# Ordering of background instructions behind the foreground matmul stream in a gated pool/convolution/MLP block kernel

A Trainium2 kernel in Tile, reviewed for correctness before it was run.

## The reference

~~~python
import jax, jax.numpy as jnp
from jax import lax
import numpy as np
D_MODEL = 1024
BATCH = 1
SEQ = 2048
DEPTH = 1
CHUNK = 64
POOL_WIDTH = D_MODEL // 2
POOL_GROUPS = 4
POOL_GROUP_DIM = POOL_WIDTH // POOL_GROUPS
POOL_WINDOWS = (2, 4, 8, 16)
CONV_WIDTH = D_MODEL // 2
CONV_K = 31
D_FF = 4 * D_MODEL
IN_COLS = POOL_WIDTH + 2 * CONV_WIDTH + 2 * D_MODEL
EPS = 1e-6
kernel_name = "hybrid_pool_conformer_conv_gated_block"
def rmsnorm(x, g):
    xf = x.astype(jnp.float32)
    y = xf * lax.rsqrt(jnp.mean(xf * xf, axis=-1, keepdims=True) + EPS)
    return (y * g.astype(jnp.float32)).astype(x.dtype)
def layernorm(x, g, b):
    xf = x.astype(jnp.float32)
    mu = jnp.mean(xf, axis=-1, keepdims=True)
    var = jnp.mean(jnp.square(xf - mu), axis=-1, keepdims=True)
    y = (xf - mu) * lax.rsqrt(var + EPS)
    return (y * g.astype(jnp.float32) + b.astype(jnp.float32)).astype(x.dtype)
def trailing_mean_minus_self(u, window):
    uf = u.astype(jnp.float32)
    c = jnp.cumsum(uf, axis=1)
    c_prev = jnp.pad(c, ((0, 0), (window, 0), (0, 0)))[:, : u.shape[1], :]
    count = jnp.minimum(jnp.arange(1, u.shape[1] + 1, dtype=jnp.float32), float(window))
    mean = (c - c_prev) / count[None, :, None]
    return (mean - uf).astype(u.dtype)
def pool_mixer(u, pool_w, pool_scale, w_pool_out):
    groups = jnp.split(u, POOL_GROUPS, axis=-1)
    pooled = jnp.stack([trailing_mean_minus_self(g, w) for g, w in zip(groups, POOL_WINDOWS)], axis=2)
    mixed = jnp.einsum('bsgc,gcd->bsgd', pooled, pool_w)
    mixed = mixed.reshape(u.shape) * pool_scale
    return mixed @ w_pool_out
def conformer_conv(glu_in, conv_w, conv_b, ln_g, ln_b, w_conv_out):
    a, gate = jnp.split(glu_in, 2, axis=-1)
    v = a * jax.nn.sigmoid(gate)
    rhs = conv_w.astype(v.dtype)[:, None, :]
    v = lax.conv_general_dilated(v, rhs, window_strides=(1,), padding=[(CONV_K - 1, 0)],
                                 dimension_numbers=('NWC', 'WIO', 'NWC'),
                                 feature_group_count=CONV_WIDTH) + conv_b
    v = layernorm(v, ln_g, ln_b)
    v = jax.nn.silu(v)
    return v @ w_conv_out
def setup_inputs(seed: int = 0) -> dict:
    key = jax.random.key(seed)
    ks = jax.random.split(key, 20)
    L, D = DEPTH, D_MODEL
    nrm = lambda k, shape, fan_in: jax.random.normal(k, shape, jnp.float32) * (fan_in ** -0.5)
    gain = lambda k, shape: 1.0 + 0.05 * jax.random.normal(k, shape, jnp.float32)
    return {
        "x": jax.random.normal(ks[0], (BATCH, SEQ, D), jnp.float32),
        "norm_mix_pre": gain(ks[1], (L, D)),
        "w_in": nrm(ks[2], (L, D, IN_COLS), D),
        "pool_w": nrm(ks[3], (L, POOL_GROUPS, POOL_GROUP_DIM, POOL_GROUP_DIM), POOL_GROUP_DIM),
        "pool_scale": gain(ks[4], (L, POOL_WIDTH)),
        "w_pool_out": nrm(ks[5], (L, POOL_WIDTH, D), POOL_WIDTH),
        "conv_w": nrm(ks[6], (L, CONV_K, CONV_WIDTH), CONV_K),
        "conv_b": 0.02 * jax.random.normal(ks[7], (L, CONV_WIDTH), jnp.float32),
        "conv_ln_g": gain(ks[8], (L, CONV_WIDTH)),
        "conv_ln_b": 0.02 * jax.random.normal(ks[9], (L, CONV_WIDTH), jnp.float32),
        "w_conv_out": nrm(ks[10], (L, CONV_WIDTH, D), CONV_WIDTH),
        "w_o": nrm(ks[11], (L, D, D), D),
        "norm_mix_post": gain(ks[12], (L, D)),
        "norm_mlp_pre": gain(ks[13], (L, D)),
        "w_up": nrm(ks[14], (L, D, D_FF), D),
        "w_down": nrm(ks[15], (L, D_FF, D), D_FF),
        "norm_mlp_post": gain(ks[16], (L, D)),
    }
def reference(x, norm_mix_pre, w_in, pool_w, pool_scale, w_pool_out, conv_w, conv_b,
              conv_ln_g, conv_ln_b, w_conv_out, w_o, norm_mix_post, norm_mlp_pre,
              w_up, w_down, norm_mlp_post):
    for l in range(DEPTH):
        h = rmsnorm(x, norm_mix_pre[l])
        proj = h @ w_in[l]
        u_pool, u_glu, g_a, g_b = jnp.split(
            proj, [POOL_WIDTH, POOL_WIDTH + 2 * CONV_WIDTH, POOL_WIDTH + 2 * CONV_WIDTH + D_MODEL], axis=-1)
        branch_a = pool_mixer(u_pool, pool_w[l], pool_scale[l], w_pool_out[l])
        branch_b = conformer_conv(u_glu, conv_w[l], conv_b[l], conv_ln_g[l], conv_ln_b[l], w_conv_out[l])
        merged = jax.nn.sigmoid(g_a) * branch_a + jax.nn.sigmoid(g_b) * branch_b
        x = x + rmsnorm(merged @ w_o[l], norm_mix_post[l])
        h = rmsnorm(x, norm_mlp_pre[l])
        f = jnp.square(jax.nn.relu(h @ w_up[l])) @ w_down[l]
        x = x + rmsnorm(f, norm_mlp_post[l])
    return x
_drawn_inputs = setup_inputs
def setup_inputs(seed=0):
    import zlib
    import numpy as np
    out = dict(_drawn_inputs(seed))
    spreads = {}
    factors = {'conv_b': 3.583, 'conv_ln_b': 6.818}
    for name, (base, spread) in spreads.items():
        noise = np.random.default_rng([zlib.crc32(name.encode()), seed]).standard_normal(out[name].shape)
        drawn = base * np.exp(spread * noise) if base else spread * noise
        out[name] = __import__('jax').numpy.asarray(drawn.astype(out[name].dtype))
    for name, factor in factors.items():
        out[name] = (out[name] * factor).astype(out[name].dtype)
    return out
~~~

## The kernel before

This version deadlocked:

~~~text
DeadlockException: Deadlock detected!
Tile ws_895_3386 (needed by I-3387, InstTensorTensor from kernel.py::92) is waiting for a slot of tag 'ws' of pool 'pws' (bufs=2); all of that tag's slots are held by ws_873_3259, ws_874_3261.
Tile wr_922_3517 (needed by I-3518, InstDMACopy from kernel.py::96) is waiting for a slot of tag 'wr' of pool 'pwr' (bufs=5); all of that tag's slots are held by wr_860_3201, wr_864_3208, wr_872_3257, wr_904_3428, wr_905_3430.
Tile v_850_3158 (needed by I-3159, InstDMACopy from kernel.py::96) is waiting for a slot of tag 'v' of pool 'pv' (bufs=2); all of that tag's slots are held by v_691_2242, v_832_3012.
If the tiles on a line above must be live at the same time, raise bufs= for their tag or give some of them another tag.
  line 963, in kernel: with tile.TileContext(nc) as tc:
~~~

~~~python
from contextlib import ExitStack, contextmanager
import concourse.bass as bass
import concourse.tile as tile
from concourse import mybir
from concourse._compat import with_exitstack
from concourse.masks import make_identity
F32 = mybir.dt.float32
F32R = mybir.dt.float32r
I32 = mybir.dt.int32
AF = mybir.ActivationFunctionType
ALU = mybir.AluOpType
NOSYNC = mybir.DependencyInfo(mybir.DependencyClass.NoSync, mybir.DependencyReason.SCHED_ONLY)
P = 128
D = 1024
SEQ = 2048
T = 512
TB = 1024
NB = SEQ // TB
DC = D // P
CPS = DC // 2
CW = 512
CC = CW // P
TAPS = 31
DFF = 4096
SLABS = DFF // D
WINDOWS = (2, 4, 8, 16)
HALO = 16
EPS = 1e-6
AHEAD = 260
URGENT = 1500
SQ = 2.0**-24
MAGIC = float(0x5F3759DF)
C_PRE = 0
C_PSC = 8
C_CB = 12
C_LG = 16
C_LB = 20
C_POST = 24
C_MPRE = 32
C_MPOST = 40
C_CNT = 48
C_CW = C_CNT + 4 * HALO
NCONST = C_CW + CC * TAPS
GLU, POOL, GA, GB = (((4, 2), (5, 3)), ((0, 1),), ((6, 8), (7, 9)), ((10, 12), (11, 13)))
IN_OCTS = GLU + POOL + GA + GB
ORDER = (7, 1, 2, 6, 4, 5, 3)
def f32(ap):
    return ap.bitcast(F32)
@with_exitstack
def block_kernel(
    ctx: ExitStack,
    tc: tile.TileContext,
    xt: bass.AP,
    w_in: bass.AP,
    w_pool: bass.AP,
    w_po: bass.AP,
    w_co: bass.AP,
    w_o: bass.AP,
    w_up: bass.AP,
    w_down: bass.AP,
    params: bass.AP,
    out: bass.AP,
):
    nc = tc.nc
    def pool(name, bufs, stack=ctx, **kw):
        return stack.enter_context(tc.tile_pool(name=name, bufs=bufs, **kw))
    PS = dict(space=bass.MemoryType.PSUM)
    p_const = pool("const", 1)
    p_dram = pool("dram", 1, space=bass.MemoryType.DRAM)
    p_sm = pool("psm", 4)
    p_wr = pool("pwr", 5)
    p_ws = pool("pws", 2)
    p_wh = pool("pwh", 3)
    p_wl = pool("pwl", 3)
    ps_mm = pool("psmm", 3, **PS)
    ps_rb = pool("psrb", 2, **PS)
    seq = [0]
    def nm(s):
        seq[0] += 1
        return f"{s}_{seq[0]}"
    def mk(pl, tag, dt=F32, shape=(P, TB)):
        return pl.tile(list(shape), dt, tag=tag, name=nm(tag))
    def dram(tag, shape=(P, TB), dt=F32):
        return p_dram.tile(list(shape), dt, tag=nm(tag), name=nm(tag))
    def two(ap):
        return ap.rearrange("p (c t) -> p c t", c=2)
    def per_token(ap):
        return ap.unsqueeze(1).to_broadcast([P, 2, T])
    def add(o, a, b):
        return nc.vector.tensor_tensor(o, a, b, op=ALU.add)
    def sub(o, a, b):
        return nc.vector.tensor_tensor(o, a, b, op=ALU.subtract)
    def mul(o, a, b):
        return nc.vector.tensor_tensor(o, a, b, op=ALU.mult)
    def load(o, src):
        return nc.sync.dma_start(o, src)
    marks = {}
    def mark(i):
        marks[i.ins.engine] = i.ins
        return i
    @contextmanager
    def behind():
        traced = nc.cur_bb.bb.instructions
        last, at = traced[-1], dict(marks)
        yield
        start = next(k for k in reversed(range(len(traced))) if traced[k] is last) + 1
        for i in traced[start:]:
            if i.engine in at:
                tc.add_manual_dep(i, at[i.engine].name, NOSYNC, reason="background")
    cst = p_const.tile([P, NCONST], F32, tag="cst", name="cst")
    load(cst, params)
    ident = p_const.tile([P, P], F32, tag="ident", name="ident")
    make_identity(nc, ident)
    ones = p_const.tile([P, P], F32R, tag="ones", name="ones")
    nc.gpsimd.memset(f32(ones), 1.0)
    inv_d = p_const.tile([P, 1], F32, tag="invd", name="inv_d")
    nc.gpsimd.memset(inv_d, 1.0 / D)
    inv_c = p_const.tile([P, 1], F32, tag="invc", name="inv_c")
    nc.gpsimd.memset(inv_c, 1.0 / CW)
    mean_c = p_const.tile([P, P], F32R, tag="meanc", name="mean_c")
    nc.gpsimd.memset(f32(mean_c), 1.0 / CW)
    zero = p_const.tile([P, TAPS - 1], F32, tag="zero", name="zero")
    nc.gpsimd.memset(zero, 0.0)
    vd = [dram("vd", (P, TAPS - 1 + SEQ)) for _ in range(CC)]
    ud = [dram("ud", (P, HALO + SEQ)) for _ in range(CC)]
    def clear_halos():
        for c in range(CC):
            load(vd[c][:, : TAPS - 1], zero)
            load(ud[c][:, :HALO], zero[:, :HALO])
    sad, sbd, mad, x1d = (
        {(b, c, t): dram(tag) for b in range(NB) for c in range(CPS) for t in (0, 1)}
        for tag in ("sad", "sbd", "mad", "x1d")
    )
    yd, zd, mxd = (
        {(b, c, p): dram(tag, dt=dt) for b in range(NB) for c in range(CC) for p in parts}
        for tag, dt, parts in (("yd", F32, (0,)), ("zd", F32, (0, 1)), ("mxd", F32, (0, 1)))
    )
    fd, lod = {}, {}
    def col(i):
        return cst[:, i : i + 1]
    def split(src, pl, tag):
        hi = mk(pl, tag, F32R)
        lo = mk(pl, tag, F32R)
        nc.scalar.copy(hi, src)
        sub(lo, src, f32(hi))
        return hi, lo
    def split_w(src, n=TB, key=None, b=0):
        hi = mk(p_wh, "wh", F32R)
        lo = mk(p_wl, "wl", F32R)
        nc.scalar.copy(hi[:, :n], src[:, :n])
        if key is not None and b:
            load(f32(lo), lod[key])
            return hi, lo
        sub(lo[:, :n], src[:, :n], f32(hi[:, :n]))
        if key is not None:
            lod[key] = dram("lod")
            load(lod[key], f32(lo))
        return hi, lo
    def load_w(src, n=TB):
        with tc.high_priority(offset=AHEAD):
            raw = mk(p_wr, "wr")
            load(raw[:, :n], src)
            return split_w(raw, n)
    def passes(n):
        order = [(0, k, p) for k in range(n - 1) for p in (0, 1)]
        order += [(1, k, 0) for k in range(n - 1)]
        return order + [(0, n - 1, 0), (0, n - 1, 1), (1, n - 1, 0)]
    def matmuls(ps, w, at, rhs, start=True, stop=True):
        order = passes(len(rhs))
        for n, (wp, k, xp) in enumerate(order):
            i = nc.tensor.matmul(
                ps,
                w[wp][:, (at + k) * P : (at + k + 1) * P],
                rhs[k][xp],
                start=start and n == 0,
                stop=stop and n == len(order) - 1,
                skip_group_check=True,
            )
        return i
    def psum(lab):
        return ps_mm.tile([P, TB], F32, tag="mm", name=nm(lab))
    def cell_rhs(cells):
        return [
            tuple(part[:, c * T : (c + 1) * T] for part in cell) for cell in cells for c in (0, 1)
        ]
    def product(ps, w, cells, start=True, stop=True):
        rhs = cell_rhs(cells)
        for q in (0, 1):
            mark(matmuls(ps[:, q * T : (q + 1) * T], w, 4 * q, rhs, start, stop))
    def weight_parts(src, key, b):
        raw, s = {}, {}
        def get(q):
            if q not in raw:
                raw[q] = mk(p_wr, "wr")
                load(raw[q], src[q])
            return raw[q]
        def minus(a, b, op=sub):
            o = mk(p_ws, "ws")
            op(o, a, b)
            return o
        def source(i):
            if i == 7:
                return minus(get(0), get(2))
            if i == 6:
                s[1] = minus(get(2), get(3), add)
                s[2] = minus(s[1], get(0))
                return s[2]
            if i == 5:
                return s[1]
            if i == 3:
                return minus(get(1), s[2])
            return get({1: 0, 2: 1, 4: 3}[i])
        def part(i):
            with tc.high_priority(offset=AHEAD):
                return split_w(source(i), key=(key, i), b=b)
        return part
    def token_parts(ops, raw, pl, tag, tmp):
        def minus(a, b):
            o = mk(*tmp)
            sub(o, a, b)
            return o
        J = (0, 1)
        B = [(0, 0), (1, 0)], [(0, 1), (1, 1)], [(2, 0), (3, 0)], [(2, 1), (3, 1)]
        for i, cells in ((7, None), (1, B[0]), (2, B[2])):
            ops[i] = []
            for j in J:
                x = minus(raw(2 + j, 1), raw(j, 1)) if cells is None else raw(*cells[j])
                ops[i].append(split(x, pl, tag))
                yield
        t1, t2 = [], []
        ops[6] = []
        for j in J:
            t1.append(minus(raw(j, 1), raw(j, 0)))
            t2.append(minus(raw(2 + j, 1), t1[j]))
            ops[6].append(split(t2[j], pl, tag))
            yield
        ops[4] = []
        for j in J:
            ops[4].append(split(minus(raw(2 + j, 0), t2[j]), pl, tag))
            yield
        for i, cells in ((3, [raw(*c) for c in B[3]]), (5, t1)):
            ops[i] = []
            for j in J:
                ops[i].append(split(cells[j], pl, tag))
                yield
    def octet(src, key, b, ops, sink, tmp, lab, bg):
        def held(ps):
            s = mk(*tmp)
            mark(nc.scalar.copy(s, ps))
            return s
        part = weight_parts(src[key], (lab, key), b)
        y = psum(lab)
        product(y, part(7), ops[7], stop=False)
        s7 = held(y)
        bg()
        x = psum(lab)
        product(x, part(1), ops[1], stop=False)
        s1 = held(x)
        bg()
        z = psum(lab)
        product(z, part(2), ops[2])
        sink(0, 0, z, s1)
        bg()
        product(x, part(6), ops[6], start=False, stop=False)
        s2 = held(x)
        bg()
        product(y, part(4), ops[4], start=False)
        sink(1, 0, y, s2)
        bg()
        product(x, part(5), ops[5], start=False, stop=False)
        sink(1, 1, x, s7)
        bg()
        product(x, part(3), ops[3], start=False)
        sink(0, 1, x, None)
        bg()
    def small(tag, n, dt=F32):
        return mk(p_sm, tag, dt, (P, T // P))[:, :n]
    def root_pe(ss, inv_n):
        st = mk(ps_rb, "rb", F32, (P, T))[:, : T // P]
        for g in range(T // P):
            nc.tensor.matmul(
                st[:, g : g + 1], ss[:, g * P : (g + 1) * P], inv_n, start=True, stop=True
            )
        return st
    def root_dve(st, q=None):
        G = T // P
        def sm(tag, dt=F32):
            return small(tag, G, dt)
        a = sm("sa")
        if q is None:
            nc.vector.tensor_scalar(a, st, EPS, None, op0=ALU.add)
        else:
            t = sm("s1")
            mul(t, st, q)
            t2 = sm("s2")
            mul(t2, t, q)
            nc.vector.tensor_scalar(a, t2, SQ**-2, EPS, op0=ALU.mult, op1=ALU.add)
        h = sm("sh", I32)
        nc.vector.tensor_scalar(h, a.bitcast(I32), 1, None, op0=ALU.logical_shift_right)
        y = sm("sy", I32)
        nc.vector.tensor_scalar(y, h, -1.0, MAGIC, op0=ALU.mult, op1=ALU.add)
        y = f32(y)
        for _ in range(3):
            t = sm("s1")
            mul(t, y, y)
            t2 = sm("s2")
            nc.vector.scalar_tensor_tensor(t2, t, -0.5, a, op0=ALU.mult, op1=ALU.mult)
            y2 = sm("sy")
            nc.vector.scalar_tensor_tensor(y2, t2, 1.5, y, op0=ALU.add, op1=ALU.mult)
            y = y2
        if q is not None:
            y2 = sm("sy")
            mul(y2, y, q)
            y = y2
        return y
    def spread_dve(y, tmp):
        G = T // P
        yh, yl = small("sp", G, F32R), small("sq", G, F32R)
        nc.vector.tensor_copy(yh, y)
        sub(yl, y, f32(yh))
        dg = mk(*tmp, F32R)
        for i, part in enumerate((yh, yl)):
            nc.vector.tensor_tensor(
                dg[:, i * T : (i + 1) * T].rearrange("p (g q) -> p g q", g=G),
                ident.unsqueeze(1).to_broadcast([P, G, P]),
                f32(part).unsqueeze(2).to_broadcast([P, G, P]),
                op=ALU.mult,
            )
        return dg
    def spread_pe(dg, w=None):
        rb = mk(ps_rb, "rb", F32, (P, T))
        for i in (0, 1):
            nc.tensor.matmul(
                rb, ones if w is None else w, dg[:, i * T : (i + 1) * T],
                start=(i == 0), stop=(i == 1),
            )
        return rb
    def inv_rms(ss, inv_n, tmp, q=None):
        with tc.high_priority(offset=URGENT):
            return spread_pe(spread_dve(root_dve(root_pe(ss, inv_n), q), tmp))
    def inv_rms_steps(ss, inv_n, tmp, got):
        st = root_pe(ss, inv_n)
        yield
        dg = spread_dve(root_dve(st), tmp)
        yield
        yield
        got(spread_pe(dg))
        yield
    class Squares:
        def __init__(self, tmp):
            self.tmp, self.ss = tmp, None
        def add(self, src, scale=1.0):
            sq = mk(*self.tmp)
            nc.scalar.activation(sq, src, AF.Square, scale=scale)
            if self.ss is None:
                self.ss = sq
            else:
                add(self.ss, self.ss, sq)
        def total(self):
            o = self.ss[:, :T]
            add(o, o, self.ss[:, T:])
            return o
    p_big = pool("pbig", 28)
    p_tr = pool("ptr", 8)
    early = ExitStack()
    p_v = pool("pv", 2, early)
    p_y = pool("py", 1, early)
    p_ss = pool("pss", 1, early)
    BIG, TR = (p_big, "big"), (p_tr, "tr")
    W = HALO + TB
    def tr(dt=F32):
        return mk(*TR, dt)
    def window(n=TB):
        return mk(p_v, "v", F32, (P, n))
    ORDER_X = ((2, 1), (0, 1), (3, 1), (1, 1), (0, 0), (1, 0), (2, 0), (3, 0))
    def gained(dst, src, gain, c):
        for i in (0, 1):
            s = slice(i * T, (i + 1) * T)
            nc.scalar.activation(dst[:, s], src[:, s], AF.Copy, scale=col(gain + 2 * c + i))
    def lazily(make):
        kept = {}
        def get(c, t):
            if (c, t) not in kept:
                kept[c, t] = make(c, t)
            return kept[c, t]
        return get
    def load_x(b):
        x = {}
        for c, t in ORDER_X:
            x[c, t] = mk(*BIG)
            load(x[c, t], xt[b, c, t])
        return x
    def first_parts(ops):
        with tc.high_priority(offset=2 * URGENT):
            x = load_x(0)
        r = {}
        for t in (1, 0):
            sq = Squares(TR)
            for c in (2, 0, 3, 1):
                sq.add(x[c, t])
            rb = inv_rms(sq.total(), inv_d, TR)
            for c in (2, 0, 3, 1):
                gained(x[c, t], x[c, t], C_PRE, c)
            r[t] = rb
        def make(c, t):
            mul(two(x[c, t]), two(x[c, t]), per_token(r[t]))
            return x[c, t]
        yield from token_parts(ops, lazily(make), *BIG, TR)
    r_in = {}
    def in_stats(b):
        r = mk(p_ss, "r")
        for t in (1, 0):
            sq = Squares(TR)
            for c in range(CPS):
                x = tr()
                load(x, xt[b, c, t])
                yield
                yield
                sq.add(x)
            ss = sq.total()
            yield
            yield
            yield from inv_rms_steps(
                ss, inv_d, TR, lambda rb: nc.scalar.copy(r[:, t * T : (t + 1) * T], rb)
            )
        r_in[b] = r
    def input_parts(b, ops):
        x = load_x(b)
        r = r_in[b]
        def make(c, t):
            gained(x[c, t], x[c, t], C_PRE, c)
            mul(two(x[c, t]), two(x[c, t]), per_token(r[:, t * T : (t + 1) * T]))
            return x[c, t]
        yield from token_parts(ops, lazily(make), *BIG, TR)
    def block_out(a, b):
        if b is None:
            return a
        o = tr()
        mark(add(o, a, b))
        return o
    def glu(b, ops, bg):
        for u in (0, 1):
            sg = {}
            def sink(m, t, ps, s):
                g = block_out(ps, s)
                if m == 0:
                    sg[t] = g if s is not None else tr()
                    mark(nc.scalar.activation(sg[t], g, AF.Sigmoid))
                else:
                    sg[t, 1] = g
                if t in sg and (t, 1) in sg:
                    o = sg[t]
                    mul(o, o, sg[t, 1])
                    for i in (0, 1):
                        at = TAPS - 1 + b * TB + t * T
                        load(vd[2 * u + i][:, at : at + T], o[:, i * T : (i + 1) * T])
            octet(w_in, u, b, ops, sink, TR, "glu", bg)
    def pool_in(b, ops, bg):
        def sink(m, t, ps, s):
            o = block_out(ps, s)
            if o is ps:
                o = tr()
                mark(nc.scalar.copy(o, ps))
            for i in (0, 1):
                at = HALO + b * TB + t * T
                load(ud[2 * m + i][:, at : at + T], o[:, i * T : (i + 1) * T])
        octet(w_in, 2, b, ops, sink, TR, "pool", bg)
    def gate(b, ops, at, to, lab, bg):
        for u in (0, 1):
            def sink(m, t, ps, s):
                g = block_out(ps, s)
                o = tr() if g is ps else g
                mark(nc.scalar.activation(o, g, AF.Sigmoid))
                load(to[b, u + 2 * m, t], o)
            octet(w_in, at + u, b, ops, sink, TR, lab, bg)
    def conv_steps(b):
        sm = mk(p_ss, "sm")
        v = None
        for c in range(CC):
            if v is None:
                v = window(TAPS - 1 + TB)
                load(v, vd[c][:, b * TB : b * TB + TAPS - 1 + TB])
                yield
                yield
            nv = None
            acc = mk(p_y, "y")
            for k in range(TAPS):
                wk = col(C_CW + c * TAPS + k)
                if k == 0:
                    nc.vector.tensor_scalar(
                        acc, v[:, :TB], wk, col(C_CB + c), op0=ALU.mult, op1=ALU.add
                    )
                else:
                    nc.vector.scalar_tensor_tensor(
                        acc, v[:, k : k + TB], wk, acc, op0=ALU.mult, op1=ALU.add
                    )
                if k == 15 and c + 1 < CC:
                    nv = window(TAPS - 1 + TB)
                    load(nv, vd[c + 1][:, b * TB : b * TB + TAPS - 1 + TB])
                yield
            v = nv
            if c == 0:
                nc.vector.tensor_copy(sm, acc)
            else:
                add(sm, sm, acc)
            load(yd[b, c, 0], acc)
            yield
        sh, sl = split(sm, *TR)
        yield
        yield
        mu = mk(p_y, "y")
        y = {}
        def prefetch(c):
            y[c] = window()
            load(y[c], yd[b, c, 0])
        for t in (0, 1):
            s = slice(t * T, (t + 1) * T)
            rb = mk(ps_rb, "rb", F32, (P, T))
            nc.tensor.matmul(rb, mean_c, sh[:, s], start=True, stop=False)
            nc.tensor.matmul(rb, mean_c, sl[:, s], start=False, stop=True)
            nc.scalar.copy(mu[:, s], rb)
            prefetch(t)
            yield
        yield
        ss = mk(p_ss, "sm")
        for c in range(CC):
            sub(y[c], y[c], mu)
            load(yd[b, c, 0], y[c])
            sq = ss if c == 0 else tr()
            nc.scalar.activation(sq, y[c], AF.Square)
            yield
            if c:
                add(ss, ss, sq)
            if c + 2 < CC:
                prefetch(c + 2)
            yield
        r = mk(p_ss, "r")
        for t in (0, 1):
            s = slice(t * T, (t + 1) * T)
            yield from inv_rms_steps(
                ss[:, s], inv_c, TR, lambda rb: nc.scalar.copy(r[:, s], rb)
            )
            prefetch(t)
        yield
        yield
        for c in range(CC):
            mul(y[c], y[c], r)
            sg, ln = tr(), tr()
            nc.scalar.activation(sg, y[c], AF.Sigmoid, scale=col(C_LG + c), bias=col(C_LB + c))
            nc.scalar.activation(ln, y[c], AF.Identity, scale=col(C_LG + c), bias=col(C_LB + c))
            yield
            mul(ln, ln, sg)
            if c + 2 < CC:
                prefetch(c + 2)
            yield
            hl = split(ln, *TR)
            yield
            for i, part in enumerate(hl):
                load(zd[b, c, i], f32(part))
            yield
    def pool_steps(b):
        pw = []
        u = {}
        def prefetch(g):
            u[g] = window(W)
            load(u[g], ud[g][:, b * TB : b * TB + W])
        prefetch(0)
        yield
        yield
        for g in range(CC):
            w = WINDOWS[g]
            s, m = u[g], 1
            while m < w:
                lo = HALO - (w - 2 * m)
                s2 = mk(p_tr, "tr", F32, (P, W))
                add(s2[:, lo:], s[:, lo:], s[:, lo - m : W - m])
                s, m = s2, 2 * m
                yield
            if b == 0:
                mul(
                    s[:, HALO : HALO + w],
                    s[:, HALO : HALO + w],
                    cst[:, C_CNT + g * HALO : C_CNT + g * HALO + w],
                )
            t = tr()
            nc.vector.scalar_tensor_tensor(
                t, s[:, HALO:], 1.0 / w, u[g][:, HALO:], op0=ALU.mult, op1=ALU.subtract
            )
            if g + 1 < CC:
                prefetch(g + 1)
            yield
            hl = split(t, *TR)
            if not pw:
                pw.append(load_w(w_pool, CW))
            yield
            yield
            ps = psum("mix")
            for t in (0, 1):
                s = slice(t * T, (t + 1) * T)
                matmuls(ps[:, s], pw[0], g, [tuple(p[:, s] for p in hl)])
            hi, lo = tr(F32R), tr(F32R)
            nc.scalar.activation(hi, ps, AF.Copy, scale=col(C_PSC + g))
            nc.vector.scalar_tensor_tensor(
                lo, ps, col(C_PSC + g), f32(hi), op0=ALU.mult, op1=ALU.subtract
            )
            yield
            load(mxd[b, g, 0], f32(hi))
            load(mxd[b, g, 1], f32(lo))
            yield
    def fetch(d, b):
        cells = []
        for c in range(CC):
            hl = mk(*BIG, F32R), mk(*BIG, F32R)
            for p in (0, 1):
                load(f32(hl[p]), d[b, c, p])
            cells.append(hl)
        return cells
    def half(cells, t):
        return [tuple(p[:, t * T : (t + 1) * T] for p in hl) for hl in cells]
    def branch_a(b, mixed, bg):
        for c in range(CPS):
            w = load_w(w_po[c])
            for t in (0, 1):
                sg = tr()
                load(sg, sad[b, c, t])
                ps = psum("A")
                for q in (0, 1):
                    mark(matmuls(ps[:, q * T : (q + 1) * T], w, CC * q, half(mixed, t)))
                with tc.high_priority(offset=URGENT):
                    mark(mul(sg, ps, sg))
                load(mad[b, c, t], sg)
                bg()
    def merge(b, bg):
        z = fetch(zd, b)
        merged = {}
        for c in range(CPS):
            w = load_w(w_co[c])
            for t in (1, 0):
                sg, ma = tr(), tr()
                load(sg, sbd[b, c, t])
                load(ma, mad[b, c, t])
                ps = psum("B")
                for q in (0, 1):
                    matmuls(ps[:, q * T : (q + 1) * T], w, CC * q, half(z, t))
                mark(mul(sg, ps, sg))
                add(sg, sg, ma)
                merged[c, t] = split(sg, *BIG)
                bg()
        return merged
    q2 = {}
    def out_proj(b, merged, halves, bg):
        o, x, rbs = {}, {}, {}
        for ts in halves:
            sq = {t: Squares(TR) for t in ts}
            for c in range(CPS):
                ws = [load_w(w_o[2 * c + i]) for i in (0, 1)]
                for t in ts:
                    ps = psum("wo")
                    for i in (0, 1):
                        matmuls(
                            ps[:, i * T : (i + 1) * T], ws[i], 0,
                            cell_rhs([merged[k, t] for k in range(CPS)]),
                        )
                    o[c, t] = mk(*BIG)
                    sq[t].add(ps)
                    gained(o[c, t], ps, C_POST, c)
                    bg()
            for t in ts:
                for c in (2, 0, 3, 1) if t else (0, 1, 2, 3):
                    x[c, t] = mk(*BIG)
                    load(x[c, t], xt[b, c, t])
                rbs[t] = inv_rms(sq[t].total(), inv_d, TR)
        def make(c, t):
            mul(two(o[c, t]), two(o[c, t]), per_token(rbs[t]))
            add(x[c, t], x[c, t], o[c, t])
            load(x1d[b, c, t], x[c, t])
            gained(o[c, t], x[c, t], C_MPRE, c)
            return o[c, t]
        return lazily(make)
    def mlp_scale(b, buf):
        for t in (0, 1):
            sq = Squares(TR)
            x = {}
            for c in range(CPS + 1):
                if c < CPS:
                    x[c] = buf()
                    load(x[c], x1d[b, c, t])
                if c:
                    sq.add(x[c - 1])
                yield
            ss = sq.total()
            yield
            st = root_pe(ss, inv_d)
            yield
            r = root_dve(st)
            q = p_const.tile([P, T // P], F32, tag=f"q{b}{t}", name=f"q{b}{t}")
            mul(q, r, r)
            q2[b, t] = q
            yield
    def mlp_up(b, ops, bg):
        for u in range(2 * SLABS):
            f = {}
            def sink(m, t, ps, s):
                o = tr()
                if s is not None:
                    mark(add(o, ps, s))
                    ps = o
                mark(nc.scalar.activation(o, ps, AF.Relu))
                nc.scalar.activation(o, o, AF.Square)
                f[m, t] = o
                def keep(i, cell):
                    fd[b, u, i] = dram("fd")
                    load(fd[b, u, i], cell)
                keep((m, t), o)
                if len(f) == 4:
                    d = tr()
                    sub(d, f[1, 1], f[0, 1])
                    keep(3, d)
                    e = tr()
                    add(e, d, f[0, 0])
                    keep(2, e)
            octet(w_up, u, b, ops, sink, TR, "up", bg)
    def none():
        pass
    def driver(n, *gens):
        gens = list(gens)
        def bg(k=n):
            with behind():
                for _ in range(k):
                    while gens:
                        try:
                            next(gens[0])
                            break
                        except StopIteration:
                            gens.pop(0)
        return bg
    def steps(gen):
        def bg():
            next(gen, None)
        return bg
    def drain(gen):
        for _ in gen:
            pass
    ALL = 10000
    ops = {}
    drain(first_parts(ops))
    clear_halos()
    glu(0, ops, none)
    conv = conv_steps(0)
    pool_in(0, ops, driver(2, conv))
    bg = driver(3, pool_steps(0), in_stats(1), conv)
    gate(0, ops, 3, sad, "ga", bg)
    gate(0, ops, 5, sbd, "gb", bg)
    mixed = fetch(mxd, 0)
    ops = {}
    parts = input_parts(1, ops)
    branch_a(0, mixed, steps(parts))
    drain(parts)
    pool_in(1, ops, driver(3, conv))
    bg = driver(3, pool_steps(1), conv)
    gate(1, ops, 3, sad, "ga", bg)
    gate(1, ops, 5, sbd, "gb", bg)
    glu(1, ops, bg)
    bg(ALL)
    merged = merge(0, none)
    raw = out_proj(0, merged, ((1, 0),), none)
    mixed = fetch(mxd, 1)
    ops = {}
    parts = token_parts(ops, raw, *BIG, TR)
    branch_a(1, mixed, steps(parts))
    drain(parts)
    bg = driver(3, mlp_scale(0, window), conv_steps(1))
    mlp_up(0, ops, bg)
    bg(ALL)
    early.close()
    p_fo = pool("pfo", 5)
    merged = merge(1, none)
    raw = out_proj(1, merged, ((1,), (0,)), none)
    ops = {}
    drain(token_parts(ops, raw, *BIG, TR))
    bg = driver(1, mlp_scale(1, lambda: mk(p_fo, "fo")))
    mlp_up(1, ops, bg)
    bg(ALL)
    acc = {}
    def weights_down(s):
        raw = lambda o, q: w_down[2 * s + o, q]
        held = {}
        def get(o, q):
            t = mk(p_wr, "wr")
            load(t, raw(o, q))
            return t
        def part(i, o):
            with tc.high_priority(offset=AHEAD):
                if i == 5:
                    t = held[o] = mk(p_ws, "ws")
                    add(t, get(o, 2), get(o, 3))
                    return split_w(t)
                if i == 6:
                    t = held[o]
                    sub(t, t, get(o, 0))
                    return split_w(t)
                if i == 3:
                    t = held[o]
                    sub(t, get(o, 1), t)
                    return split_w(t)
                if i == 7:
                    t = mk(p_ws, "ws")
                    sub(t, get(o, 0), get(o, 2))
                    return split_w(t)
                return split_w(get(o, {1: 0, 2: 1, 4: 3}[i]))
        return part
    TOK = {
        7: (3, None),
        1: ((0, 0), None),
        2: ((1, 0), None),
        6: (2, None),
        4: ((1, 0), 2),
        5: ((0, 1), (0, 0)),
        3: ((1, 1), None),
    }
    def down_product(s, i, b, w, bg=None):
        with tc.high_priority(offset=AHEAD):
            cells = []
            for j in (0, 1):
                u = 2 * s + j
                a, m = TOK[i]
                t = tr()
                load(t, fd[b, u, a])
                if m is not None:
                    t2 = tr()
                    load(t2, fd[b, u, m])
                    sub(t, t, t2)
                hi, lo = mk(p_fo, "fo", F32R), tr(F32R)
                nc.scalar.copy(hi, t)
                sub(lo, t, f32(hi))
                cells.append((hi, lo))
        for o in (0, 1):
            ps = psum("down")
            product(ps, w[o], cells)
            if s == 0:
                acc[i, o, b] = mk(*BIG)
                mark(nc.scalar.copy(acc[i, o, b], ps))
            else:
                a = acc[i, o, b]
                mark(add(a, a, ps))
            if bg is not None:
                bg()
    def finish_half(b, t, y):
        sq = Squares(TR)
        for c in range(CPS):
            sq.add(y[c], SQ)
            yield
        ss = sq.total()
        yield
        st = root_pe(ss, inv_d)
        yield
        dg = spread_dve(root_dve(st, q2[b, t]), TR)
        yield
        rb = spread_pe(dg)
        x = {}
        for c in range(CPS + 1):
            if c < CPS:
                x[c] = tr()
                load(x[c], x1d[b, c, t])
                gained(y[c], y[c], C_MPOST, c)
                yield
            if c:
                mul(two(y[c - 1]), two(y[c - 1]), per_token(rb))
                add(x[c - 1], x[c - 1], y[c - 1])
                load(out[b, c - 1, t], x[c - 1])
                yield
    DOWN = (5, 6, 1, 3, 7, 4, 2)
    for s in range(SLABS - 1):
        part = weights_down(s)
        for i in DOWN:
            w = [part(i, o) for o in (0, 1)]
            for b in range(NB):
                down_product(s, i, b, w)
    left = []
    for b in range(NB):
        part = weights_down(SLABS - 1)
        y = {}
        for i in DOWN:
            w = [part(i, o) for o in (0, 1)]
            bg = driver(3, *left)
            down_product(SLABS - 1, i, b, w, bg)
            for o in (0, 1):
                A = lambda k: acc[k, o, b]
                if i == 1:
                    add(A(6), A(6), A(1))
                    add(A(5), A(5), A(6))
                    add(A(2), A(2), A(1))
                if i == 3:
                    add(A(3), A(3), A(5))
                    y[o, 1] = A(3)
                if i == 7:
                    add(A(5), A(5), A(7))
                    y[o + 2, 1] = A(5)
                    add(A(7), A(7), A(6))
                if i == 4:
                    add(A(4), A(4), A(7))
                    y[o + 2, 0] = A(4)
                if i == 2:
                    y[o, 0] = A(2)
            if i == 7:
                left.append(finish_half(b, 1, {c: y[c, 1] for c in range(CPS)}))
        left.append(finish_half(b, 0, {c: y[c, 0] for c in range(CPS)}))
    for gen in left:
        drain(gen)
def kernel(**inputs):
    import numpy as np
    import concourse.bacc as bacc
    from concourse.bass_utils import run_bass_kernel_spmd
    g = {k: np.asarray(a)[0] for k, a in inputs.items()}
    def tiles(w):
        k, m = w.shape
        return w.reshape(k // P, P, m // P, P).transpose(2, 1, 0, 3)
    def pairs(w):
        return tiles(w).reshape(4, 2, P, 4, P).transpose(0, 2, 1, 3, 4)
    def cols(w):
        return w.reshape(-1, P).T
    def octets(w, which):
        t = tiles(w)
        o = [
            [t[2 * pair[m] : 2 * pair[m] + 2, :, 4 * k : 4 * k + 4] for m in (0, 1) for k in (0, 1)]
            for pair in which
        ]
        return np.stack([np.stack(q) for q in o]).transpose(0, 1, 3, 2, 4, 5).reshape(-1, 4, P, D)
    counts = np.stack(
        [w / np.minimum(np.arange(1, HALO + 1, dtype=np.float32), w) for w in WINDOWS]
    ).astype(np.float32)
    params = np.concatenate(
        [
            cols(g["norm_mix_pre"]),
            cols(g["pool_scale"]),
            cols(g["conv_b"]),
            cols(g["conv_ln_g"]),
            cols(g["conv_ln_b"]),
            cols(g["norm_mix_post"]),
            cols(g["norm_mlp_pre"]),
            cols(g["norm_mlp_post"]),
            np.broadcast_to(counts.reshape(1, -1), (P, 4 * HALO)),
            g["conv_w"].reshape(TAPS, CC, P).transpose(2, 1, 0).reshape(P, CC * TAPS),
        ],
        axis=1,
    )
    up_octs = [(4 * s + e, 4 * s + 2 + e) for s in range(SLABS) for e in (0, 1)]
    arrays = {
        "xt": g["x"].reshape(NB, 2, T, CPS, 2, P).transpose(0, 3, 1, 5, 4, 2).reshape(NB, CPS, 2, P, TB),
        "w_in": octets(g["w_in"], IN_OCTS),
        "w_pool": g["pool_w"].transpose(1, 0, 2).reshape(P, CW),
        "w_po": pairs(g["w_pool_out"]).reshape(4, P, D),
        "w_co": pairs(g["w_conv_out"]).reshape(4, P, D),
        "w_o": tiles(g["w_o"]).reshape(8, P, D),
        "w_up": octets(g["w_up"], up_octs),
        "w_down": np.concatenate([octets(w, ((0, 2), (1, 3))) for w in g["w_down"].reshape(4, D, D)]),
        "params": params,
    }
    arrays = {k: np.ascontiguousarray(a) for k, a in arrays.items()}
    nc = bacc.Bacc("TRN2", target_bir_lowering=False, num_devices=1, dynamic_dma_scratch_size=1024)
    args = [nc.dram_tensor(k, a.shape, F32, kind="ExternalInput").ap() for k, a in arrays.items()]
    args.append(nc.dram_tensor("out", (NB, CPS, 2, P, TB), F32, kind="ExternalOutput").ap())
    with tile.TileContext(nc) as tc:
        block_kernel(tc, *args)
    r = run_bass_kernel_spmd(nc, [arrays], core_ids=[0])
    y = np.asarray(r.results[0]["out"]).reshape(NB, CPS, 2, P, 2, T)
    return y.transpose(0, 2, 5, 1, 4, 3).reshape(1, SEQ, D)
~~~

## The change

The kernel hides convolution, pooling and statistics work behind the matmul octets by tracing generator steps inside `behind()` and tying each step to the latest marked foreground instruction of its engine. Engines that never receive a mark, chiefly the queue that issues DMAs, used to be left free, so background loads could run far ahead and take slots early. The change gives such instructions a scheduling edge to the latest marked matmul. Background loads then advance at the pace of the foreground, which should remove the reported slot deadlock.

~~~diff
--- before.py
+++ after.py
@@ -104,10 +104,11 @@
         last, at = traced[-1], dict(marks)
         yield
         start = next(k for k in reversed(range(len(traced))) if traced[k] is last) + 1
         for i in traced[start:]:
-            if i.engine in at:
-                tc.add_manual_dep(i, at[i.engine].name, NOSYNC, reason="background")
+            to = at.get(i.engine, at.get(mybir.EngineType.PE))
+            if to is not None:
+                tc.add_manual_dep(i, to.name, NOSYNC, reason="background")
     cst = p_const.tile([P, NCONST], F32, tag="cst", name="cst")
     load(cst, params)
     ident = p_const.tile([P, P], F32, tag="ident", name="ident")
     make_identity(nc, ident)
~~~

## The check

The check is the build for the chip, then a run in the instruction-level simulator with its race detector on. The run must end, and the outputs must be finite and agree with the reference within bounds. The ways it can end:

A. it passes
B. a data race: two accesses to the same memory (SBUF, PSUM or DRAM) that nothing orders, a PSUM bank conflict among them
C. a semaphore race: a wait that different increments can meet, or an increment or clear that is not ordered with a wait and can change what the wait sees
D. deadlock or hang: instructions wait on each other for ever, whether the build finds the cycle, the simulator stops, or the run times out
E. NaN or inf turns up in an output or on the way
F. wrong values: finite, but they differ from the reference by more than the check allows
G. a read of memory that was never written or still holds another tile's data, or an access out of bounds
H. the build refuses the kernel: no space, an operand or instruction that the hardware rules do not allow, or a check of the builder such as low-precision accumulation
I. the chip stops the program with an error

## The review, before the run

The first question is whether the new edge breaks the reported cycle, so the three tile names need decoding. `nm` counts every tile made through `mk`, `psum` or `dram`, and twice for each DRAM tile. Counting through the trace puts `v_691` at the conv window for c=1, `v_832` at the window for c=2, and `v_850` at `u[0]` of `pool_steps(1)`. My totals fall a constant four short of the printed numbers.

**Tag `v`, two slots.**
- `pool_in(0)` runs 7×2 = 14 conv steps.
- The four gate octets of block 0 run 84 steps: 32 pool, 28 `in_stats`, 24 conv.
- `pool_in(1)` runs 21 more, so conv stops at step 59.
- Channel 0 takes steps 1–34, so step 35 is c=1, k=0 and step 59 is c=1, k=24.
- `if k == 15 and c + 1 < CC` has already loaded the c=2 window at step 50.
- Both slots are therefore held, and the c=1 window still has taps 25–30 to serve.

Next comes `bg = driver(3, pool_steps(1), conv)`. It exhausts all 32 pool steps before it resumes conv. The first pool step is `prefetch(0)`, which needs a third `v` slot. Tap 25 comes only in the eleventh `bg()` call, in the second gate octet, and tap 30 two calls later.

**Can the remaining taps move ahead?** They run on the vector engine, which is in `at`. Their edge is unchanged: they stay behind the latest `mark(add(o, a, b))`, an add from octet two. That add writes a `tr` tile.

Tiles of one tag are first written in traced order. `tr_851`, the first `s2` of the pool, precedes every later `tr` tile and is written by `add(s2[:, lo:], s[:, lo:], s[:, lo - m : W - m])`, which reads `u[0]`. The cycle is:
- `u[0]` waits for the c=1 window;
- that window waits for conv tap 30;
- tap 30 waits for the octet-two marked add;
- that add's `tr` tile waits behind `tr_851`;
- `tr_851` waits for `u[0]`.

The foreground cannot drain around it. `held(x)` for part 1 needs a `tr` after `tr_851`. The `w_pool` split copy sits behind that marked copy, so `wr_860` stays held. The later weight halves then stall in `wh` and `wl` order. Part 5 never releases `ws_873`, so `ws_895` waits. This accounts for the other two lines of the report.

**Effect of the change.** `to = at.get(i.engine, at.get(mybir.EngineType.PE))` only adds predecessors to DMAs. It does not change traced order within a tag, `p_v = pool("pv", 2, early)`, the order of generators in the driver, or the vector edges. An added edge cannot open a cycle that contains none of the old freedom. `v_850` must still follow both conv windows.

**Checked and found safe.**
- The new edge itself points backwards in the trace, because `marks` is copied before the yield; it makes no direct cycle.
- In block 0 the pool needs only one slot beside conv's c=0 window; each `prefetch(g + 1)` follows the last read of `u[g]`.
- Each 512-column matmul group covers one bank of the two-bank `mm` tile. The three `mm` tiles and two `rb` tiles total eight banks.
- Split start/stop makes the `x` and `y` accumulations run over part 1, 6, 5, 3 and part 7, 4.
- Halos are cleared by `clear_halos()`, and `lo:` limits pool reads to written columns.
- Numerics are unchanged by a scheduling edge.

The least trusted place is `driver(3, pool_steps(1), conv)` entered with conv at c=1, k=24 and two `v` slots. Finishing c=1 first, or a third `v` slot, would open this cycle.

Chances: A 4%, B 1%, C 0.5%, D 90%, E 0.5%, F 1%, G 0.5%, H 2%, I 0.5%.

Forecast: D

## The result

The version deadlocked.

~~~text
DeadlockException: Deadlock detected!
Tile v_850_3158 (needed by I-3159, InstDMACopy from kernel.py::96) is waiting for a slot of tag 'v' of pool 'pv' (bufs=2); all of that tag's slots are held by v_691_2242, v_832_3012.
Tile ws_895_3386 (needed by I-3387, InstTensorTensor from kernel.py::92) is waiting for a slot of tag 'ws' of pool 'pws' (bufs=2); all of that tag's slots are held by ws_873_3259, ws_874_3261.
Tile wr_922_3517 (needed by I-3518, InstDMACopy from kernel.py::96) is waiting for a slot of tag 'wr' of pool 'pwr' (bufs=5); all of that tag's slots are held by wr_860_3201, wr_864_3208, wr_872_3257, wr_904_3428, wr_905_3430.
If the tiles on a line above must be live at the same time, raise bufs= for their tag or give some of them another tag.
  line 964, in kernel: with tile.TileContext(nc) as tc:
~~~

## The repair

A later version passed the same check. Against the failing version:

~~~diff
--- before.py
+++ after.py
@@ -563,7 +563,7 @@
         pw = []
         u = {}
         def prefetch(g):
-            u[g] = window(W)
+            u[g] = mk(p_tr, "tr", F32, (P, W))
             load(u[g], ud[g][:, b * TB : b * TB + W])
         prefetch(0)
         yield
~~~

## Why

**Who holds and who waits, in code order.** Tile names come from one counter, so differences can be counted from the code.

- The first holder is conv's c=1 window, `v_691`. It is made at conv step 18 (c=0, k=15). Pool and statistics steps take 60 of the gates' steps and conv had 14 before them, so this is gate step 64: the first `bg()` of block 0's fourth gate octet.
- From there, the rest of that octet with conv's `acc` ends at 729. `fetch` takes 8 (737), `branch_a` 28 (765), `load_x` 8 (773) and `token_parts` 36 (809).
- `pool_in(1)` reaches 831 at its fourth `bg()`, where conv step 50 (c=1, k=15) makes the second holder, `v_832`, the c=2 window.
- The rest of `pool_in(1)` uses 833–842. The next octet's part 7 uses 843–849. Its first `bg()` makes the waiter, `v_850`, which is `prefetch(0)` of `pool_steps(1)`.

**The cycle.**

- When `bg = driver(3, pool_steps(1), conv)` starts, conv stands at step 59 (c=1, k=24). Both slots of `p_v = pool("pv", 2, early)` are held.
- `v_691` is released only after tap 30. The 32 pool steps come first, so taps 25–30 are traced in `bg()` calls 11 to 13, inside the second gate octet.
- There `behind()` ties them to that octet's marked adds in `block_out`, which write `tr` tiles.
- `tr` tiles are first written in code order. `tr_851` is ahead of those adds, and its writer reads `u[0]`, which is `v_850`.
- So `v_850` waits for tap 30, and tap 30 waits for `v_850`.

**The other two lines follow.**

- `held` for part 1 writes `tr_855`, behind `tr_851`.
- The `w_pool` copy from `wr_860` into `wh_861` is tied to that marked copy, so every later `wh` tile waits.
- Part 5's copy therefore never frees `ws_873`. Part 3's `ws_895` needs that slot, because it reads `ws_874` itself.
- `wr_864` and `wr_872` wait for the copies of parts 2 and 4. `wr_904` and `wr_905` wait behind `ws_895`. `wr_922` finds no slot.

**The change.** `to = at.get(i.engine, at.get(mybir.EngineType.PE))` alters only instructions whose engine has no mark, the loads among them. The cycle runs through vector edges that existed already, `tr` order and two `v` slots. The tool names the same tiles and holders before and after.

**The repair.** `u[g] = mk(p_tr, "tr", F32, (P, W))` takes the pool windows out of tag `v`. `u[0]` now waits for one of eight `tr` slots, and conv's two windows no longer stand in its way. The `tr` tag already held `(P, W)` tiles (`s2`), so its slot size does not grow. This removes the wait itself and is a cure. It is the only line of the repair, and it passes with the edited `behind()` still in place, so that edge is not the fault.

**Not settled.** It is not run whether the repair would pass without the new edge, nor whether `bufs=3` for `pv`, or running conv to the end of c=1 first, would pass.

## On a chip

Nothing reaches the chip: the exception is raised at `with tile.TileContext(nc) as tc:`, before the kernel's call to `run_bass_kernel_spmd`. The wait is over slots while the program is being scheduled, so no program with this fault exists to run. This rests on the tool message and the kernel code.

## The review in hindsight

The review was right. The deciding step was counting generator steps to find conv's position when the driver changed: "step 59 is c=1, k=24", with the c=2 window "already loaded … at step 50". That showed both `v` slots taken before `prefetch(0)`.

It then closed the circle through the unchanged vector edge and `tr` order, and derived the `ws` and `wr` lines as consequences. It also saw that the changed line "only adds predecessors to DMAs", so the old cycle had to remain.

One small looseness: it said its totals fell "a constant four short" and did not resolve that. Counting differences instead, from `v_691` to `v_832` to `v_850` and on to `wr_922`, matches every printed number exactly and leaves no remainder to explain. Its two suggested ways out, finishing c=1 first or a third `v` slot, are not run; the repair took a third way, another tag.

## What to carry to other kernels

When a change is meant to cure a slot deadlock, write out the cycle from the tool's waiters and holders and check that the change removes one of its links. Here scheduling edges were only added, to loads among them the waiting load of `v_850`; no link was removed, and the same tiles came back. Where two background generators share a tag, count the steps to the point where one is suspended and the other starts, and add up the slots held there. If the suspended one holds them all and can resume only behind the other, give one of them a different tag, and count that tag's slots in the same way.
